# A change to a kernel

A Trainium2 kernel in Tile. Each change is traced through the code before it is run; then its result is given, and at the end why.

## The inputs

From the reference program:

~~~python
D_MODEL = 1024
BATCH = 1
SEQ = 1024
DEPTH = 2
PLE_DIM = 256
HEAD_DIM = 64
DA_HEADS = 4
DA_V = 2 * HEAD_DIM
DA_QK = DA_HEADS * 2 * HEAD_DIM
DA_WIDTH = DA_HEADS * DA_V
MLA_HEADS = 8
MLA_NOPE = 64
MLA_ROPE = 32
MLA_V = 64
MLA_Q_RANK = 256
MLA_KV_RANK = 128
MLA_WIDTH = MLA_HEADS * MLA_V
SW_HEADS = 8
SW_KV_HEADS = 2
SW_GROUP = SW_HEADS // SW_KV_HEADS
SW_WINDOW = 128
SW_WIDTH = SW_HEADS * HEAD_DIM
N_BRANCHES = 3
REL_BUCKETS = 32
REL_MAX_DIST = 128
BIAS_HEADS = DA_HEADS + SW_HEADS
Q_BLOCK = 128
ROPE_THETA = 10000.0
EPS = 1e-6
NEG = -1e30
IN_SIZES = (DA_QK, DA_QK, DA_WIDTH, DA_WIDTH,
            MLA_Q_RANK, MLA_KV_RANK, MLA_ROPE, MLA_WIDTH,
            SW_HEADS * HEAD_DIM, SW_KV_HEADS * HEAD_DIM, SW_KV_HEADS * HEAD_DIM, SW_WIDTH,
            N_BRANCHES * D_MODEL)
IN_TOTAL = sum(IN_SIZES)
kernel_name = "hybrid_diffattn_mla_swa_gated_merge"
_drawn_inputs = setup_inputs
def setup_inputs(seed: int = 0) -> dict:
    key = jax.random.key(seed)
    ks = jax.random.split(key, 24)
    f32 = jnp.float32
    def nrm(k, shape, scale):
        return jax.random.normal(k, shape, f32) * scale
    def gain(k, shape):
        return 1.0 + 0.05 * jax.random.normal(k, shape, f32)
    start = jax.random.randint(ks[2], (BATCH, 1), 0, 4096, dtype=jnp.int32)
    positions = start + jnp.arange(SEQ, dtype=jnp.int32)[None, :]
    return {
        "x": nrm(ks[0], (BATCH, SEQ, D_MODEL), 1.0),
        "p": nrm(ks[1], (DEPTH, BATCH, SEQ, PLE_DIM), 1.0),
        "positions": positions,
        "rel_bias": nrm(ks[3], (REL_BUCKETS, BIAS_HEADS), 0.3),
        "norm_pre": gain(ks[4], (DEPTH, D_MODEL)),
        "norm_post": gain(ks[5], (DEPTH, D_MODEL)),
        "w_in": nrm(ks[6], (DEPTH, D_MODEL, IN_TOTAL), D_MODEL ** -0.5),
        "da_lambda": nrm(ks[7], (DEPTH, 4, HEAD_DIM), 0.1),
        "da_subln": gain(ks[8], (DEPTH, DA_V)),
        "mla_q_norm": gain(ks[9], (DEPTH, MLA_Q_RANK)),
        "mla_w_qb": nrm(ks[10], (DEPTH, MLA_Q_RANK, MLA_HEADS * (MLA_NOPE + MLA_ROPE)), MLA_Q_RANK ** -0.5),
        "mla_kv_norm": gain(ks[11], (DEPTH, MLA_KV_RANK)),
        "mla_w_kvb": nrm(ks[12], (DEPTH, MLA_KV_RANK, MLA_HEADS * (MLA_NOPE + MLA_V)), MLA_KV_RANK ** -0.5),
        "sw_sinks": nrm(ks[13], (DEPTH, SW_HEADS), 0.5),
        "w_br_a": nrm(ks[14], (DEPTH, DA_WIDTH, D_MODEL), DA_WIDTH ** -0.5),
        "w_br_b": nrm(ks[15], (DEPTH, MLA_WIDTH, D_MODEL), MLA_WIDTH ** -0.5),
        "w_br_c": nrm(ks[16], (DEPTH, SW_WIDTH, D_MODEL), SW_WIDTH ** -0.5),
        "w_out": nrm(ks[17], (DEPTH, D_MODEL, D_MODEL), D_MODEL ** -0.5),
        "w_ple_gate": nrm(ks[18], (DEPTH, D_MODEL, D_MODEL), D_MODEL ** -0.5),
        "w_ple_proj": nrm(ks[19], (DEPTH, PLE_DIM, D_MODEL), PLE_DIM ** -0.5),
    }
def setup_inputs(seed=0):
    import zlib
    import numpy as np
    out = dict(_drawn_inputs(seed))
    spreads = {}
    factors = {'mla_q_norm': 6.614, 'mla_kv_norm': 3.902, 'sw_sinks': 8.0}
    for name, (base, spread) in spreads.items():
        noise = np.random.default_rng([zlib.crc32(name.encode()), seed]).standard_normal(out[name].shape)
        drawn = base * np.exp(spread * noise) if base else spread * noise
        out[name] = __import__('jax').numpy.asarray(drawn.astype(out[name].dtype))
    for name, factor in factors.items():
        out[name] = (out[name] * factor).astype(out[name].dtype)
    return out
~~~

## The kernel

This version passes the check below. Parts that the changes do not touch are left out, as marked.

~~~python
import math
from contextlib import ExitStack
import numpy as np
import concourse.bacc as _bacc
import concourse.bass as bass
import concourse.tile as tile
from concourse import mybir
from concourse.bass_utils import run_bass_kernel_spmd
F32 = mybir.dt.float32
F32R = mybir.dt.float32r
I32 = mybir.dt.int32
AF = mybir.ActivationFunctionType
ALU = mybir.AluOpType
AX = mybir.AxisListType
P = 128
S = 1024
D = 1024
DEPTH = 2
KT = D // P
PLE = 256
NEG = -1e30
EPS = 1e-6
FILL = (3, 2, 2, 1, 1, 5, 3)
BANKS = dict(mm=2, av=1, sc=3, tr=2)
OFF = dict(aq=0, ak=512, av=1024, az=1536, bq=2048, bkv=2304, bkr=2432, bz=2464,
           cq=2976, ck=3488, cv=3616, cz=3744, g=4256)
ROPE_INV = (
    1.0, 0.5623413324356079, 0.3162277638912201, 0.17782793939113617,
# ... lines 29 to 31 left out
TWO_PI = (6.283203125, -1.7762184143066406e-05, -5.5631971918046474e-08, -4.298538521657624e-12)
POW20_MOD = (0.3369140625, -8.803496893960983e-05)
PI_BELOW = 3.1415925
MLA_SCALE = 96.0 ** -0.5
def t5_bucket(n):
    if n < 16:
        return n
    return min(16 + int(math.log(n / 16) / math.log(8.0) * 16), 31)
def consts_main():
    c = np.zeros((P, 260), np.float32)
    c[:, 0:128] = np.eye(P, dtype=np.float32)
    q, j = np.arange(P)[:, None], np.arange(P)[None, :]
    c[:, 128:256] = np.where(j > q, np.float32(NEG), np.float32(0.0))
    for p in range(P):
        c[p, 256] = np.float32(ROPE_INV[p % 16])
    return c
class Builder:
    def __init__(self, tc, ctx, io):
        self.tc, self.nc, self.ctx, self.io = tc, tc.nc, ctx, io
        self.n = 0
    def uid(self, s):
        self.n += 1
        return f"{s}_{self.n}"
    def pool(self, name, ctx=None, **kw):
        kw.setdefault("bufs", 1)
        return (ctx or self.ctx).enter_context(self.tc.tile_pool(name=self.uid(name), **kw))
    def copy(self, eng, out, in_, scale=None):
        nc = self.nc
        if eng == "a":
            if scale is None:
                nc.scalar.copy(out, in_)
            else:
                nc.scalar.activation(out, in_, AF.Copy, scale=scale)
        else:
            e = nc.vector if eng == "v" else nc.gpsimd
            if scale is None:
                e.tensor_copy(out, in_)
            else:
                e.tensor_scalar(out, in_, scale, None, ALU.mult)
    def split(self, H, L, src, he="a", le="v", scale=None):
        nc = self.nc
        self.copy(he, H, src, scale)
        h = H.bitcast(F32)
        if scale is None:
            (nc.vector if le == "v" else nc.gpsimd).tensor_tensor(L, src, h, ALU.subtract)
        else:
            nc.vector.scalar_tensor_tensor(L, src, scale, h, ALU.mult, ALU.subtract)
    def keep(self, ins):
        return self.tc.keep_in_program_order(ins)
    def mm(self, ps, terms):
        n = len(terms)
        for i, (w, x) in enumerate(terms):
            self.nc.tensor.matmul(ps, w, x, start=i == 0, stop=i == n - 1)
    def setup(self):
# ... lines 86 to 92 left out
        self.ones = cp.tile([P, P], F32, name="ones")
        nc.vector.memset(self.ones, 1.0)
        self.eps = cp.tile([P, 1], F32, name="eps")
        nc.vector.memset(self.eps, EPS)
        nc.scalar.activation(pe.tile([P, 1], F32, name="root"), self.eps, AF.Sqrt)
        self.x0 = [pe.tile([P, D], F32, tag="x", bufs=8, name=self.uid("x")) for _ in range(8)]
        self.pe = pe
        cm = cp.tile([P, 260], F32, name="cm")
        pre = [cp.tile([P, 8], F32, name=f"pre{l}") for l in range(DEPTH)]
        self.pi = cp.tile([P, P], I32, name="pi")
        self.tb = pe.tile([P, 32, 12], F32, name="tb")
        self.W0 = []
        def load_x(t):
            nc.sync.dma_start(self.x0[t], io["x"][0, t * P:(t + 1) * P, :])
# ... lines 107 to 124 left out
        self.ps = self.pool("psum", space=bass.MemoryType.PSUM)
        self.dr = self.pool("dram", space=bass.MemoryType.DRAM)
        self.xT_d = self.dr.tile([D, S], F32, name="xT_d")
        self.o_d = {(l, b): self.dr.tile([512, S], F32, name=f"o_d{l}{b}")
                    for l in range(DEPTH) for b in "abc"}
        self.g_d = self.dr.tile([3 * D, S], F32, name="g_d")
        self.z_d = {(l, b): self.dr.tile([512, S], F32, name=f"z_d{l}{b}")
                    for l in range(DEPTH) for b in "abc"}
        self.bias_d = self.dr.tile([P, 12 * 384], F32, name="bias_d")
        self.rope_d = self.dr.tile([3, 16, S], F32, name="rope_d")
        self.r_d = {(l, b): self.dr.tile([n, S], F32, name=f"r_d{l}{b}")
                    for l in range(DEPTH) for b, n in (("a", 4), ("b", 8), ("c", 8))}
        self.vecs = [{"pre": pre[l]} for l in range(DEPTH)]
    def setup_vecs(self):
        nc, io, cp = self.nc, self.io, self.cp
        for l in range(DEPTH):
# ... lines 141 to 144 left out
            for nm, src, k in (("subln", io["da_subln"][l], 1), ("qn", io["mla_q_norm"][l], 2),
                               ("kvn", io["mla_kv_norm"][l], 1), ("post", io["norm_post"][l], 8)):
                t = cp.tile([P, k], F32, name=f"{nm}{l}")
# ... lines 148 to 150 left out
    def setup_lambda(self, tp):
        nc, io = self.nc, self.io
        for l in range(DEPTH):
            lm = tp.tile([P, 4, 64], F32, tag="lm", name=f"lm{l}")
# ... lines 155 to 157 left out
            pr = tp.tile([P, 2, 64], F32, tag="pr", name=f"pr{l}")
            lv = lm.rearrange("p (a b) d -> p a b d", b=2)
            nc.gpsimd.tensor_tensor(pr, lv[:, :, 0, :], lv[:, :, 1, :], ALU.mult)
            sm = tp.tile([P, 2], F32, tag="sm", name=f"sm{l}")
# ... lines 162 to 164 left out
            nlam = self.cp.tile([P, 1], F32, name=f"nlam{l}")
# ... lines 166 to 168 left out
            sub = self.cp.tile([P, 1], F32, name=f"sub{l}")
            nc.gpsimd.tensor_scalar(sub, self.vecs[l]["subln"], 1.0 - lam_init, None, ALU.mult)
            self.vecs[l]["sub"] = sub
    def setup_bias(self, tp):
# ... lines 173 to 176 left out
        G = tp.tile([P, 12, 384], F32, name="G")
# ... lines 178 to 186 left out
    def setup_trig(self, tp):
        nc, pi = self.nc, self.pi
        ang, v, k, d1, d0, a1 = (tp.tile([P, P], F32, name=n) for n in
                                 ("ang", "vv", "kk", "d1", "d0", "a1"))
        V = nc.vector
        def rnd(out, in_, step):
            m = 1.5 * 2.0 ** 23 * step
            V.tensor_scalar(out, in_, m, None, ALU.add)
            V.tensor_scalar(out, out, m, None, ALU.subtract)
        def fold(x, dc):
            for d, c in dc:
                V.scalar_tensor_tensor(x, d, -TWO_PI[c], x, ALU.mult, ALU.add)
# ... lines 199 to 218 left out
        tr = tp.tile([P, 3, P], F32, name="trig")
        sn = tp.tile([P, 2, P], F32, name="sincos")
# ... lines 221 to 226 left out
        self.cosT = self.cp.tile([P, 8, 2, 16], F32, name="cosT")
        self.sinT = self.cp.tile([P, 8, 2, 16], F32, name="sinT")
# ... lines 229 to 240 left out
    def load_raw(self, src, pool=None, bufs=2, tag="w"):
        kt, n = src.shape[0] // P, src.shape[1]
        raw = (pool or self.w).tile([P, kt, n], F32, tag=tag + "r", bufs=bufs, name=self.uid("wr"))
        self.nc.sync.dma_start(raw, src.rearrange("(k p) n -> p k n", p=P))
        return raw
    def load_w(self, src, arr=None, le="v", pool=None, bufs=2, tag="w"):
        pool = pool or self.w
        kt, n = src.shape[0] // P, src.shape[1]
        raw = self.W0.pop(0) if self.W0 else self.load_raw(src, pool, bufs, tag)
        if arr is not None:
            return arr(raw)
        H = pool.tile([P, kt, n], F32R, tag=tag + "H", bufs=bufs, name=self.uid("wH"))
        L = pool.tile([P, kt, n], F32R, tag=tag + "L", bufs=bufs, name=self.uid("wL"))
        with self.tc.high_priority():
            self.split(H, L, raw, he="a", le=le)
        return H, L
    def psum(self, tag):
        return self.ps.tile([P, 512], F32, tag=tag, bufs=BANKS[tag],
                            name=self.uid(tag))
    def group(self, ps, kts, stat, mov):
        terms = []
        for kt in range(kts):
            sH, sL = stat(kt)
            mH, mL = mov(kt)
            terms += [(sH, mH), (sH, mL), (sL, mH)]
        n = len(terms)
        for i, (w, x) in enumerate(terms):
            self.nc.tensor.matmul(ps, w, x, start=i == 0, stop=i == n - 1)
            if i % 6 == 5:
                yield
    def unit(self, W, kts, rhs, evac, c0=0, halves=(0, 1), m=P, tag="mm"):
        H, L = W
        for hf in halves:
            ps = self.psum(tag)
            yield from self.group(ps[:m], kts, lambda kt: (H[:, kt, c0:c0 + m], L[:, kt, c0:c0 + m]),
                                  lambda kt: rhs[hf][kt])
            with self.tc.high_priority():
                evac(hf, ps)
            yield
    def big_tiles(self):
        return [[tuple(self.big.tile([P, 512], F32R, tag="big", bufs=32, name=self.uid("big"))
                       for _ in range(2)) for kt in range(KT)] for hf in range(2)]
    def win(self, l, c, n=P):
        return self.io["w_in"][l][:, c:c + n]
    def later(self, *gens, front=False):
        gens = list(gens)
        if front:
            i = 1 if self.fillers and self.fillers[0] is self.started else 0
            self.fillers[i:i] = gens
        else:
            self.fillers += gens
        return gens
    def fill(self, n):
        while n > 0 and self.fillers:
            self.started = self.fillers[0]
            try:
                next(self.fillers[0])
                n -= 1
            except StopIteration:
                self.fillers.pop(0)
    def drain(self, *gens):
        if self.fillers and self.fillers[0] is self.started and self.started not in gens:
            gens = (self.started, *gens)
        for g in gens:
            for _ in g:
                pass
            if g in self.fillers:
                self.fillers.remove(g)
    @staticmethod
    def by_halves(*units):
        for hf in range(2):
            for u in units:
                for _ in range(5):
                    next(u)
        for u in units:
            next(u, None)
    def weave(self, gen, n):
        for _ in gen:
            self.fill(n)
    def sq_add(self, pool, st, src, eng="g"):
        nc = self.nc
        if st is None:
            acc = pool.tile([P, 512], F32, tag="acc", bufs=2, name=self.uid("acc"))
            nc.scalar.activation(acc, src, AF.Square)
            return acc
        sq = pool.tile([P, 512], F32, tag="sq", bufs=2, name=self.uid("sq"))
        nc.scalar.activation(sq, src, AF.Square)
        (nc.gpsimd if eng == "g" else nc.vector).tensor_tensor(st, st, sq, ALU.add)
        return st
    def rstd(self, pool, acc, n):
        nc = self.nc
        ps = self.psum("tr")
# ... lines 333 to 335 left out
        st = pool.tile([P, 4], F32, tag="rs", bufs=2, name=self.uid("rs"))
        nc.scalar.activation(st, ps[:, 0:4], AF.Sqrt, bias=self.eps, scale=1.0 / n)
        nc.vector.reciprocal(st, st)
        dg = pool.tile([P, 4, P], F32, tag="dg", bufs=1, name=self.uid("dg"))
# ... lines 340 to 345 left out
    def norm_split(self, pool, x, w, rs, H, L, he="a", le="v"):
        nc = self.nc
        m = pool.tile([P, 512], F32, tag="m", bufs=2, name=self.uid("m"))
        nc.vector.scalar_tensor_tensor(m, x, w, rs, ALU.mult, ALU.mult)
        self.split(H, L, m, he, le)
    def entry(self):
        nc = self.nc
        w = self.vecs[0]["pre"]
        self.hT = self.big_tiles()
        pl = self.pe
        for hf in range(2):
            xs = self.x0[hf * 4:hf * 4 + 4]
            for x in xs:
                sq = pl.tile([P, D], F32, tag="xsq", bufs=1, name=self.uid("xsq"))
                st = pl.tile([P, 2], F32, tag="xst", bufs=4, name=self.uid("xst"))
                nc.scalar.activation(sq, x, AF.Square, accum_out=st[:, 0:1])
                nc.scalar.activation(st[:, 0:1], st[:, 0:1], AF.Sqrt, bias=self.eps, scale=1.0 / D)
                nc.vector.reciprocal(st[:, 1:2], st[:, 0:1])
                nc.vector.tensor_scalar(x, x, st[:, 1:2], None, ALU.mult)
            for kt in range(KT):
                ps = self.psum("sc" if kt % 2 else "tr")
                for t in range(4):
                    self.nc.tensor.transpose(ps[:, t * P:(t + 1) * P], xs[t][:, kt * P:(kt + 1) * P],
                                        self.ident)
                H, L = self.hT[hf][kt]
                wk = w[:, kt:kt + 1]
                nc.scalar.activation(H, ps, AF.Copy, scale=wk)
                nc.vector.scalar_tensor_tensor(L, ps, wk, H.bitcast(F32), ALU.mult, ALU.subtract)
    def z_unit(self, l, b, j):
        W = self.load_w(self.win(l, OFF[b + "z"] + j * P))
        def evac(hf, ps):
            st = self.zp.tile([P, 512], F32, tag="zs", bufs=2, name=self.uid("zs"))
            self.copy("a", st, ps)
            self.nc.sync.dma_start(
                self.z_d[l, b][j * P:(j + 1) * P, hf * 512:(hf + 1) * 512], st)
        yield from self.unit(W, KT, self.hT, evac)
    def g_unit(self, l, bi, j):
        W = self.load_w(self.win(l, OFF["g"] + bi * D + j * P))
        def evac(hf, ps):
            st = self.zp.tile([P, 512], F32, tag="zs", bufs=2, name=self.uid("zs"))
            self.copy("a", st, ps)
            r0 = bi * D + j * P
            self.nc.sync.dma_start(self.g_d[r0:r0 + P, hf * 512:(hf + 1) * 512], st)
        yield from self.unit(W, KT, self.hT, evac)
    def stack_q(self, pool, l, c, tiles):
        W = self.load_w(self.win(l, c))
        def evac(hf, ps):
            sl = slice(hf * 512, hf * 512 + 512)
            for m in range(2):
                self.split(tiles[m][0:64, sl], tiles[m][64:128, sl], ps[m * 64:m * 64 + 64], scale=0.125)
        yield from self.unit(W, KT, self.hT, evac)
    def stack_k(self, pool, l, c, tiles, swapped):
        W = self.load_w(self.win(l, c))
        def evac(hf, ps):
            sl = slice(hf * 512, hf * 512 + 512)
            for m in range(2):
                self.split(tiles[m][0:64, sl], tiles[m][64:128, sl], ps[m * 64:m * 64 + 64])
                self.nc.sync.dma_start(swapped[m][0:64, sl].bitcast(F32), tiles[m][64:128, sl].bitcast(F32))
                self.nc.sync.dma_start(swapped[m][64:128, sl].bitcast(F32), tiles[m][0:64, sl].bitcast(F32))
        yield from self.unit(W, KT, self.hT, evac)
    def rows_q(self, pool, l, c, tiles):
        W = self.load_w(self.win(l, c))
        def evac(hf, ps):
            sl = slice(hf * 512, hf * 512 + 512)
            for m in range(2):
                a, b = slice(m * 64, m * 64 + 64), slice(64 - m * 64, 128 - m * 64)
                self.split(tiles[m][a, sl], tiles[m][b, sl], ps[a], scale=0.125)
        yield from self.unit(W, KT, self.hT, evac)
    def rows_k(self, pool, l, c, tiles, low):
        W = self.load_w(self.win(l, c))
        def evac(hf, ps):
            sl = slice(hf * 512, hf * 512 + 512)
            for m in range(2):
                a, b = slice(m * 64, m * 64 + 64), slice(64 - m * 64, 128 - m * 64)
                self.split(tiles[m][a, sl], low[a, sl], ps[a])
                self.nc.sync.dma_start(tiles[m][b, sl].bitcast(F32), tiles[m][a, sl].bitcast(F32))
        yield from self.unit(W, KT, self.hT, evac)
    def v_unit(self, pool, l, c, put):
        W = self.load_w(self.win(l, c))
        def evac(hf, ps):
            vT = pool.tile([P, 512], F32, tag="vT", bufs=1, name=self.uid("vT"))
            self.copy("a", vT, ps)
            tr = self.psum("tr")
            for t in range(4):
                self.nc.tensor.transpose(tr[:, t * P:(t + 1) * P], vT[:, t * P:(t + 1) * P], self.ident)
            put(hf, tr.rearrange("p (t d) -> p t d", t=4))
        yield from self.unit(W, KT, self.hT, evac)
    def put_rows(self, pool, l, b, R):
        n = R.shape[1]
        tr = self.psum("tr")
        self.nc.tensor.transpose(tr[:n, 0:P], R, self.ident)
        rt = self.zp.tile([n, P], F32, tag="rt", name=self.uid("rt"))
        self.nc.vector.tensor_copy(rt, tr[:n, 0:P])
        self.nc.sync.dma_start(self.r_d[l, b].rearrange("h (i p) -> (h i) p", p=P), rt)
    def wt_tiles(self, pool, bufs=2):
        return tuple(pool.tile([P, 512], F32R, tag=t, bufs=bufs, name=self.uid(t)) for t in ("wtH", "wtL"))
    def diag_tiles(self, pool):
        self.diag = [tuple(pool.tile([P, 512], F32R, name=self.uid("wd")) for _ in range(2))
                     for _ in range(2)]
        for t in self.diag:
            for x in t:
                self.nc.gpsimd.memset(x[:, 0:P].bitcast(F32), 0.0)
    def sw(self, l):
        nc = self.nc
        with ExitStack() as ctx:
            pl = self.pool("sw", ctx)
            sink = pl.tile([P, 8], F32, name=self.uid("sink"))
            nc.gpsimd.dma_start(sink, self.io["sw_sinks"][l:l + 1, :].to_broadcast([P, 8]))
            bias = pl.tile([P, 8, 256], F32, name=self.uid("swb"))
            nc.gpsimd.dma_start(bias, self.bias_ap(4, 8))
            pe = self.pool("swe", ctx, side="right")
            kA = [pe.tile([P, S], F32R, name=self.uid("kA")) for _ in range(2)]
            qs = [pe.tile([P, S], F32R, name=self.uid("q")) for _ in range(2)]
            kB = [pl.tile([P, S], F32R, name=self.uid("kB")) for _ in range(2)]
            qs += [pl.tile([P, S], F32R, name=self.uid("q")) for _ in range(6)]
            Vp = pl.tile([P, 2, 2, 4, P], F32R, name=self.uid("Vp"))
            self.sums = pl.tile([P, 8, 8], F32, name=self.uid("sums"))
            R = pl.tile([P, 8, 8], F32, name=self.uid("R"))
            def put(hf, tr):
                for g in range(2):
                    self.split(Vp[:, g, hf, :, 0:64], Vp[:, g, hf, :, 64:128],
                               tr[:, :, g * 64:(g + 1) * 64])
            self.by_halves(self.stack_k(pl, l, OFF["ck"], kA, kB),
                           self.stack_q(pl, l, OFF["cq"], qs[0:2]))
            self.drain(self.stack_q(pl, l, OFF["cq"] + P, qs[2:4]))
            self.drain(self.v_unit(pl, l, OFF["cv"], put))
            rest = self.later(self.stack_q(pl, l, OFF["cq"] + 2 * P, qs[4:6]),
                              self.stack_q(pl, l, OFF["cq"] + 3 * P, qs[6:8]), front=True)
            late = None
            for g in range(2):
                if g == 1:
                    self.drain(*rest)
                    if not l:
                        self.setup_vecs()
                        self.setup_lambda(pl)
                        self.setup_trig(pl)
                for i in range(8):
                    t = self.sw_tile(l, pl, g, i, bias, sink, qs, kA[g], kB[g], Vp)
                    next(t)
                    self.fill(FILL[0])
# ... lines 486 to 493 left out
    def sw_tile(self, l, pl, g, i, bias, sink, qs, kA, kB, Vp):
        nc = self.nc
        v = self.vecs[l]
        k0 = 0 if i else P
        w = 256 - k0
        nk = w // P
        pss, mx = [], pl.tile([P, 4], F32, tag="mx", bufs=4, name=self.uid("mx"))
        for c in range(2):
            ps = self.psum("sc").rearrange("p (h k) -> p h k", h=2)
            for hh in range(2):
                q = qs[g * 4 + c * 2 + hh][:, i * P:(i + 1) * P]
                sl = slice((i - 1) * P + k0, (i + 1) * P)
                self.mm(ps[:, hh, k0:], [(q, kA[:, sl]), (q, kB[:, sl])])
            h0 = g * 4 + c * 2
            nc.vector.tensor_tensor(ps[:, :, k0:], ps[:, :, k0:], bias[:, h0:h0 + 2, k0:], ALU.add)
            nc.vector.tensor_reduce(mx[:, 2 * c:2 * c + 2], ps[:, :, k0:], AX.X, ALU.max)
            pss.append(ps)
        sk = sink[:, g * 4:g * 4 + 4]
        st = pl.tile([P, 3, 4], F32, tag="st", bufs=4, name=self.uid("st"))
# ... lines 513 to 517 left out
        e = pl.tile([P, 4, 256], F32, tag="e", bufs=3, name=self.uid("e"))
        for h in range(4):
            nc.scalar.activation(e[:, h, k0:], pss[h // 2][:, h % 2, k0:], AF.Exp,
                                 bias=nm[:, h:h + 1], accum_out=sm[:, h:h + 1])
        nc.vector.tensor_tensor(self.sums[:, g * 4:g * 4 + 4, i], sm, es, ALU.add)
        yield
        terms = []
        for kk in range(nk):
            tr = self.psum("tr")
            for h in range(4):
                self.nc.tensor.transpose(tr[:, h * P:(h + 1) * P], e[:, h, k0 + kk * P:k0 + (kk + 1) * P],
                                    self.ident)
            H, L = self.wt_tiles(pl, 3)
            self.split(H, L, tr)
            t = i - nk + 1 + kk
            vp = Vp[:, g, t // 4, t % 4, :]
            terms += [(vp, H), (vp, L)]
        av = self.psum("sc" if i % 2 else "av")
        self.mm(av, terms)
        o = self.fold_halves(pl, av, 512)
        nc.sync.dma_start(
            self.o_d[l, "c"][g * 256:(g + 1) * 256, i * P:(i + 1) * P].rearrange("(h d) q -> d h q", d=64),
            o.rearrange("p (h q) -> p h q", h=4))
    def fold_halves(self, pl, av, n):
        lo = self.zp.tile([64, n], F32, tag="o", bufs=2, name=self.uid("lo"))
        self.copy("a", lo, av[64:128, :n])
        self.nc.vector.tensor_tensor(lo, av[0:64, :n], lo, ALU.add)
        return lo
    def bias_ap(self, h0, n):
        b = self.bias_d
        return bass.AP(tensor=b.tensor, offset=b.offset + h0 * 384 + 127,
                       ap=[[12 * 384 - 1, P], [384, n], [1, 256]])
    @staticmethod
    def chunks(n):
        if n <= 512:
            return [(0, n)]
        a = max(n - 512, 256)
        return [(0, a), (a, n - a)]
    def rows(self, pl, n, terms, near, sums):
        nc = self.nc
        ch = self.chunks(n)
        st = pl.tile([P, 2], F32, tag="st", bufs=8, name=self.uid("st"))
        pss = []
        for c, (k0, w) in enumerate(ch):
            ps = self.psum("sc")
            self.mm(ps[:, :w], [(q, k[:, k0:k0 + w]) for q, k in terms])
            near(ps, k0, w)
            nc.vector.tensor_reduce(st[:, c:c + 1], ps[:, :w], AX.X, ALU.max, negate=len(ch) == 1)
            pss.append(ps)
        if len(ch) == 2:
            nc.vector.tensor_reduce(st[:, 0:1], st[:, 0:2], AX.X, ALU.max, negate=True)
        e = pl.tile([P, S], F32, tag="e", bufs=4, name=self.uid("e"))
        for c, (k0, w) in enumerate(ch):
            nc.scalar.activation(e[:, k0:k0 + w], pss[c][:, :w], AF.Exp, bias=st[:, 0:1],
                                 accum_out=sums[:, c:c + 1])
        return e
    def two(self, pss, qs, ks, low, at=(0, 1)):
        nc = self.nc
        for ps, q, k in zip(pss, qs, ks):
            nc.tensor.matmul(ps, q, k, start=True, stop=False)
        for ps, q, m in zip(pss, qs, at):
            a = slice(m * 64, m * 64 + 64)
            nc.tensor.matmul(ps, q[a], low[a], start=False, stop=True)
    def two_rows(self, pl, n, qs, kA, kL, near, sums):
        nc = self.nc
# ... lines 583 to 586 left out
        w = ch[0][1]
        pss = [[self.psum("sc")] for _ in range(2)]
        sts = [pl.tile([P, 2], F32, tag="st", bufs=8, name=self.uid("st")) for _ in range(2)]
        self.two([p[0][:, :w] for p in pss], qs, [x[:, :w] for x in kA], kL[:, :w])
        for m in range(2):
            near(pss[m][0], 0, w)
            nc.vector.tensor_reduce(sts[m][:, 0:1], pss[m][0][:, :w], AX.X, ALU.max, negate=len(ch) == 1)
        for m in range(2):
            st = sts[m]
            if len(ch) == 2:
                k0, w1 = ch[1]
                ps = self.psum("sc")
                a = slice(m * 64, m * 64 + 64)
                self.mm(ps[:, :w1], [(qs[m], kA[m][:, k0:n]), (qs[m][a], kL[a, k0:n])])
                near(ps, k0, w1)
                nc.vector.tensor_reduce(st[:, 1:2], ps[:, :w1], AX.X, ALU.max)
                nc.vector.tensor_reduce(st[:, 0:1], st[:, 0:2], AX.X, ALU.max, negate=True)
                pss[m].append(ps)
            e = pl.tile([P, S], F32, tag="e", bufs=4, name=self.uid("e"))
            for c, (k0, w) in enumerate(ch):
                nc.scalar.activation(e[:, k0:k0 + w], pss[m][c][:, :w], AF.Exp, bias=st[:, 0:1],
                                     accum_out=sums[m][:, c:c + 1])
            pss[m], ps, out = None, None, [e]
            del e
            yield out.pop()
    def weighted(self, pl, ws, b, vterms):
        nc = self.nc
        terms = []
        av = self.av = self.psum("av")
        self.square_sums(av)
        def add(last):
            for i, (w, x) in enumerate(terms):
                self.nc.tensor.matmul(av[:, 0:256], w, x, start=self.first and not i,
                            stop=last and i == len(terms) - 1)
            self.first = self.first and not terms
            terms.clear()
        self.first = True
        for kp in range(b + 1):
            tr = self.psum("tr")
            if kp == b:
                self.diag.reverse()
            H, L = self.diag[0] if kp == b else self.wt_tiles(pl)
            for a in range(2):
                kt = 2 * kp + 1 - a
                for q in range(2):
                    if kt <= 2 * b + q:
                        self.nc.tensor.transpose(tr[:, (2 * a + q) * P:(2 * a + q + 1) * P],
                                       ws[q][:, kt * P:(kt + 1) * P], self.ident)
            z = P if kp == b else 0
            self.split(H[:, z:], L[:, z:], tr[:, z:])
            add(False)
            for a in (1, 0):
                kt = 2 * kp + 1 - a
                terms += vterms(kt, H[:, a * 256:(a + 1) * 256], L[:, a * 256:(a + 1) * 256])
            yield
        add(True)
    def square_sums(self, ps):
        if self.squares:
            sq, ms = self.squares
            for q in range(2):
                self.nc.tensor.matmul(ps[:, 256 + q:257 + q], sq[:, q * P:(q + 1) * P],
                                      self.ones[:, 0:1], start=True, stop=True)
            self.nc.vector.tensor_copy(ms, ps[:, 256:258])
            self.squares = None
    def da(self, l):
        nc = self.nc
        v = self.vecs[l]
        with ExitStack() as ctx:
            pl = self.pool("da", ctx)
            bias = pl.tile([P, 4, 256], F32, name=self.uid("dab"))
            nc.sync.dma_start(bias, self.bias_ap(0, 4))
            heads = []
            self.diag_tiles(pl)
            s0 = pl.tile([P, 4, 8], F32, name=self.uid("s0"))
            ms = pl.tile([P, 4, 8], F32, name=self.uid("ms"))
            self.s0, self.ms = s0, ms
            def prep(h):
                t = {}
                for nm in ("q", "kA"):
                    t[nm] = [pl.tile([P, S], F32R, tag=f"{nm}{m}", bufs=2, name=self.uid(nm))
                             for m in range(2)]
                t["kL"] = pl.tile([P, S], F32R, tag="kL", bufs=2, name=self.uid("kL"))
                for nm in ("VH", "VL"):
                    t[nm] = pl.tile([P, 8, P], F32R, tag=nm, bufs=2, name=self.uid(nm))
                def put(hf, tr):
                    sl = slice(hf * 4, hf * 4 + 4)
                    self.split(t["VH"][:, sl], t["VL"][:, sl], tr)
                heads.append(t)
                return (self.rows_k(pl, l, OFF["ak"] + h * P, t["kA"], t["kL"]),
                        self.rows_q(pl, l, OFF["aq"] + h * P, t["q"]),
                        self.v_unit(pl, l, OFF["av"] + h * P, put))
            for g in prep(0):
                self.weave(g, 1)
            late = iter(())
            for h in range(4):
                nxt = []
                for b in range(4):
                    late = self.da_block(l, pl, h, b, heads[h], bias, late)
                    if not b and h < 3:
                        nxt = self.later(*prep(h + 1), front=True)
                self.drain(*nxt)
            self.weave(late, FILL[1])
            self.square_sums(self.psum("av"))
            f = lambda t: t.rearrange("p h i -> p (h i)")
            s0, ms = f(s0), f(ms)
            nc.vector.reciprocal(s0, s0)
            nc.vector.tensor_tensor(ms, ms, s0, ALU.mult)
            nc.vector.tensor_tensor(ms, ms, s0, ALU.mult)
            nc.scalar.activation(ms, ms, AF.Sqrt, bias=self.eps, scale=1.0 / P)
            nc.vector.reciprocal(ms, ms)
            nc.vector.tensor_tensor(ms, ms, s0, ALU.mult)
            self.put_rows(pl, l, "a", ms)
            self.fill(FILL[6])
    def da_block(self, l, pl, h, b, t, bias, late):
# ... lines 701 to 703 left out
        for i in (2 * b, 2 * b + 1):
            n = (i + 1) * P
            es = []
            def near(ps, k0, w):
                a = max(n - 256, k0)
                if a < k0 + w:
                    nc.vector.tensor_tensor(ps[:, a - k0:w], ps[:, a - k0:w],
                                            bias[:, h, a - n + 256:k0 + w - n + 256], ALU.add)
            sm = pl.tile([P, 6], F32, tag="sm", bufs=4, name=self.uid("sm"))
            two = self.two_rows(pl, n, [x[:, i * P:(i + 1) * P] for x in t["q"]], t["kA"], t["kL"],
                                near, [sm[:, 0:2], sm[:, 2:4]])
            es.append(next(two))
            next(late, None)
            self.fill(FILL[2])
# ... lines 718 to 734 left out
        def vterms(kt, H, L):
            return [(t["VH"][:, kt], H), (t["VH"][:, kt], L), (t["VL"][:, kt], H)]
        def rest():
            yield from self.weighted(pl, ws, b, vterms)
            o = self.zp.tile([P, 256], F32, tag="o", bufs=2, name=self.uid("o"))
            av = self.av
            self.copy("a", o, av[:, :256])
            sq = pl.tile([P, 256], F32, tag="sq", bufs=2, name=self.uid("sq"))
            nc.scalar.activation(sq, av[:, :256], AF.Square)
            self.squares = sq, self.ms[:, h, 2 * b:2 * b + 2]
            nc.sync.dma_start(self.o_d[l, "a"][h * P:(h + 1) * P, b * 256:(b + 1) * 256], o)
        return rest()
    def mla(self, l):
        nc, io = self.nc, self.io
        v = self.vecs[l]
        with ExitStack() as ctx:
            pl = self.pool("mla", ctx)
            kH = [pl.tile([P, S], F32R, name=self.uid("kH")) for _ in range(2)]
            kL = [pl.tile([P, S], F32R, name=self.uid("kL")) for _ in range(2)]
            cq = [[tuple(pl.tile([P, 512], F32R, name=self.uid("cq")) for _ in range(2))
                   for _ in range(2)] for _ in range(2)]
            ckv = [[tuple(pl.tile([P, 512], F32R, name=self.uid("ckv")) for _ in range(2))]
                   for _ in range(2)]
            tq = pl.tile([P, S], F32, name=self.uid("tq"))
# ... lines 759 to 767 left out
            sums = pl.tile([P, 8, 8, 2], F32, name=self.uid("sums"))
            nc.gpsimd.memset(sums, 0.0)
            self.sums = sums
            def prep(h):
                def arr(raw):
                    H = self.w.tile([P, 2, P], F32R, tag="wH", bufs=2, name=self.uid("wH"))
                    L = self.w.tile([P, 2, P], F32R, tag="wL", bufs=2, name=self.uid("wL"))
                    with self.tc.high_priority():
                        for d0, s0, n in ((0, 0, 96), (96, 80, 16), (112, 64, 16)):
                            self.split(H[:, :, d0:d0 + n], L[:, :, d0:d0 + n], raw[:, :, s0:s0 + n])
                    return H, L
                W = self.load_w(io["mla_w_qb"][l][:, h * 96:(h + 1) * 96], arr)
                qH, qL = (pq.tile([P, S], F32R, tag=t, bufs=2, name=self.uid(t)) for t in ("qH", "qL"))
                def evac_q(hf, ps):
                    sl = slice(hf * 512, hf * 512 + 512)
                    m = pq.tile([P, 512], F32, tag="m", bufs=1, name=self.uid("m"))
                    nc.vector.tensor_tensor(m, ps, tq[:, sl], ALU.mult)
                    self.split(qH[:, sl], qL[:, sl], m)
                yield from self.unit(W, 2, cq, evac_q)
                heads.setdefault(h, {})["q"] = qH, qL
            def prep_kv(h):
                u = h % 2
                vp = pl.tile([P, 8, P], F32R, tag="vp", bufs=2, name=self.uid("vp"))
                def evac_kv(hf, ps):
                    sl = slice(hf * 512, hf * 512 + 512)
                    vT = pl.tile([P, 512], F32, tag="vT", name=self.uid("vT"))
                    self.copy("a", vT, ps)
                    self.split(kH[u][0:64, sl], kL[u][0:64, sl], vT[0:64], le="g")
                    tr = self.psum("tr")
                    for t in range(4):
                        self.nc.tensor.transpose(tr[:, t * 64:(t + 1) * 64], vT[64:128, t * P:(t + 1) * P],
                                            self.ident[64:128, 64:128])
                    t4 = slice(hf * 4, hf * 4 + 4)
                    self.split(vp[:, t4, 0:64], vp[:, t4, 64:128],
                               tr[:, 0:256].rearrange("p (t d) -> p t d", t=4))
                W = self.load_w(io["mla_w_kvb"][l][:, h * P:(h + 1) * P])
# ... lines 804 to 818 left out
            R = pl.tile([P, 8, 8], F32, name=self.uid("R"))
# ... lines 820 to 822 left out
    def mla_entry(self, l, p2, kH, kL, cq, ckv):
        nc = self.nc
        v = self.vecs[l]
        N = 416
        WH = p2.tile([P, KT, N], F32R, name=self.uid("WH"))
        WL = p2.tile([P, KT, N], F32R, name=self.uid("WL"))
        for c in range(4):
            sl = slice(2 * c, 2 * c + 2)
            raw = self.w.tile([P, 2, N], F32, tag="wr", bufs=2, name=self.uid("wr"))
# ... lines 832 to 835 left out
        for hf in range(2):
            raws = []
            st = p2.tile([P, 2, 4], F32, tag="st", bufs=2, name=self.uid("st"))
            for t in range(4):
# ... lines 840 to 844 left out
                r = p2.tile([P, 512], F32, tag="raw", bufs=5, name=self.uid("raw"))
                nc.vector.tensor_copy(r[:, :N], ps[:, :N])
                sq = p2.tile([P, 256], F32, tag="sq", bufs=2, name=self.uid("sq"))
# ... lines 848 to 851 left out
                rot = p2.tile([P, 2, 32], F32, tag="rot", bufs=2, name=self.uid("rot"))
# ... lines 853 to 866 left out
            for j in range(4):
# ... lines 868 to 870 left out
                if j < 3:
                    H, L = cq[hf][j] if j < 2 else ckv[hf][0]
# ... lines 873 to 879 left out
    def mla_block(self, l, pl, h, b, q, k, vp, late):
        nc = self.nc
        ws = []
        for i in (2 * b, 2 * b + 1):
            n = (i + 1) * P
            def near(ps, k0, w):
                if k0 + w == n:
                    nc.vector.tensor_tensor(ps[:, w - P:w], ps[:, w - P:w], self.cmask, ALU.add)
# ... lines 888 to 893 left out
        def vterms(kt, H, L):
            return [(vp[:, kt], H), (vp[:, kt], L)]
        def rest():
            yield from self.weighted(pl, ws, b, vterms)
            o = self.fold_halves(pl, self.av, 256)
            nc.sync.dma_start(self.o_d[l, "b"][h * 64:(h + 1) * 64, b * 256:(b + 1) * 256], o)
        return rest()
    def merge(self, l):
        nc, io = self.nc, self.io
        v = self.vecs[l]
        with ExitStack() as ctx:
            pl = self.pool("merge", ctx)
            y = [[pl.tile([P, 512], F32, name=self.uid("y")) for _ in range(KT)] for _ in range(2)]
            while self.fillers:
                self.drain(self.fillers[0])
            for bi, b in enumerate("abc"):
                if b == "b":
                    og = [[tuple(self.big.tile([P, 512], F32R, tag="big", bufs=32, name=self.uid("og"))
                                 for _ in range(2)) for _ in range(4)] for _ in range(2)]
                else:
                    og = [[tuple(pl.tile([P, 512], F32R, tag=t, bufs=8, name=self.uid(t))
# ... lines 915 to 920 left out
                for j in range(KT):
                    if j % 2 == 0:
                        W = self.load_w(io["w_br_" + b][l][:, j * P:(j + 2) * P])
                    r0 = bi * D + j * P
                    s = pl.tile([P, S], F32, tag="sig", bufs=4, name=self.uid("sig"))
                    nc.sync.dma_start(s, self.g_d[r0:r0 + P, :])
                    nc.scalar.activation(s, s, AF.Sigmoid)
                    def evac(hf, ps):
                        yy, sh = y[hf][j], s[:, hf * 512:(hf + 1) * 512]
                        if b == "a":
                            nc.vector.tensor_tensor(yy, ps, sh, ALU.mult)
                            return
                        nc.vector.tensor_tensor(sh, ps, sh, ALU.mult)
                        if b == "b":
                            nc.gpsimd.tensor_tensor(yy, sh, yy, ALU.add)
                        else:
                            nc.vector.tensor_tensor(yy, sh, yy, ALU.add)
                            self.split(*self.yT[hf][j], yy)
                    for hf in range(2):
                        tag = ("mm", "sc", "tr", "mm", "sc", "tr", "sc")[(16 * bi + 2 * j + hf) % 7]
                        self.drain(self.unit(W, 4, og, evac, c0=(j % 2) * P, halves=(hf,), tag=tag))
    def gated(self, l, pl, b, hf, j, out):
        nc = self.nc
        src = (slice(j * P, (j + 1) * P), slice(hf * 512, (hf + 1) * 512))
        o = pl.tile([P, 512], F32, tag="o", bufs=3, name=self.uid("o"))
        z = pl.tile([P, 512], F32, tag="z", bufs=3, name=self.uid("z"))
        nc.sync.dma_start(o, self.o_d[l, b][src])
        nc.sync.dma_start(z, self.z_d[l, b][src])
        rb = pl.tile([P, 512], F32, tag="rb", bufs=3, name=self.uid("rb"))
        rd, ns = self.r_d[l, b], 1 if b == "a" else 2
        for a in range(ns):
            nc.sync.dma_start(
                rb[a * P // ns:(a + 1) * P // ns],
                rd[j * ns + a:j * ns + a + 1, src[1]].to_broadcast([P // ns, 512]))
        sg = pl.tile([P, 512], F32, tag="sg", bufs=3, name=self.uid("sg"))
        nc.scalar.activation(sg, z, AF.Sigmoid)
        nc.gpsimd.tensor_tensor(sg, sg, z, ALU.mult)
        if b == "a":
            nc.vector.scalar_tensor_tensor(o, o, self.vecs[l]["sub"], rb, ALU.mult, ALU.mult)
        else:
            nc.gpsimd.tensor_tensor(o, o, rb, ALU.mult)
        nc.vector.tensor_tensor(o, o, sg, ALU.mult)
        self.split(*out, o)
    def tail(self, l):
        nc, io = self.nc, self.io
        v = self.vecs[l]
        with ExitStack() as ctx:
            pl = self.pool("tail", ctx)
            pT = [[tuple(pl.tile([P, 512], F32R, name=self.uid("pT")) for _ in range(2))
                   for _ in range(2)] for _ in range(2)]
            def load_p(hf):
                pt = pl.tile([P, 4, PLE], F32, tag="pt", name=self.uid("pt"))
                nc.sync.dma_start(
                    pt, io["p"][l, 0, hf * 512:(hf + 1) * 512, :].rearrange("(t p) d -> p t d", p=P))
                for kt in range(2):
                    tr = self.psum("tr")
                    for t in range(4):
                        self.nc.tensor.transpose(tr[:, t * P:(t + 1) * P], pt[:, t, kt * P:(kt + 1) * P],
                                            self.ident)
                    self.split(*pT[hf][kt], tr)
            xn = [[pl.tile([P, 512], F32, name=self.uid("xn")) for _ in range(KT)] for _ in range(2)]
            xnT = self.big_tiles()
            c2 = ctx.enter_context(ExitStack())
            px = self.pool("tailx", c2, side="right")
            for hf in range(2):
                acc, xs = None, []
                if not l:
                    for t in range(4):
                        x = px.tile([P, D], F32, tag="x", bufs=4, name=self.uid("x"))
# ... lines 990 to 992 left out
                for j in range(KT):
                    W = self.load_w(io["w_out"][l][:, j * P:(j + 1) * P], le="v")
                    def evac(h_, ps):
                        nonlocal acc
                        nc.vector.tensor_copy(xn[hf][j], ps)
                        acc = self.sq_add(pl, acc, ps, "v" if j == KT - 1 else "g")
# ... lines 999 to 1002 left out
                for j in range(KT):
                    x = xn[hf][j]
                    if l:
                        xo = px.tile([P, 512], F32, tag="xo", bufs=3, name=self.uid("xo"))
# ... lines 1007 to 1021 left out
            def put_out(hf, j):
                for t in range(4):
                    tr = self.psum("tr")
                    for kk in range(4):
                        self.nc.tensor.transpose(tr[:, kk * P:(kk + 1) * P],
                                       xn[hf][j + kk][:, t * P:(t + 1) * P], self.ident)
                    ot = pl.tile([P, 512], F32, tag="ot", bufs=4, name=self.uid("ot"))
                    self.copy("av"[t % 2], ot, tr)
                    r0 = hf * 512 + t * P
                    nc.sync.dma_start(io["out"][r0:r0 + P, j * P:(j + 4) * P], ot)
                    yield
            for hf in range(2):
                acc = None
                for j in range(KT):
                    if j % 4 == 0:
                        Wp = self.load_w(io["w_ple_proj"][l][:, j * P:(j + 4) * P], pool=pl, tag="p", bufs=1)
                    W = self.load_w(io["w_ple_gate"][l][:, j * P:(j + 1) * P], le="v")
                    x = xn[hf][j]
                    sg = pl.tile([P, 512], F32, tag="sg", bufs=2, name=self.uid("sg"))
                    def evac_p(h_, ps):
                        self.pp = ps
                    def evac_g(h_, ps):
                        nc.scalar.activation(sg, ps, AF.Sigmoid)
# ... lines 1045 to 1081 left out
def program(tc, **io):
    with ExitStack() as ctx:
        Builder(tc, ctx, io).build()
NAMES = ("x", "p", "positions", "rel_bias", "norm_pre", "norm_post", "w_in", "da_lambda", "da_subln",
         "mla_q_norm", "mla_w_qb", "mla_kv_norm", "mla_w_kvb", "sw_sinks", "w_br_a", "w_br_b", "w_br_c",
         "w_out", "w_ple_gate", "w_ple_proj")
def kernel(**inputs):
    arrays = {n: np.ascontiguousarray(np.asarray(inputs[n])) for n in NAMES}
    arrays["cm"] = consts_main()
    nc = _bacc.Bacc("TRN2", target_bir_lowering=False, num_devices=1)
    io = {n: nc.dram_tensor(n, a.shape, mybir.dt.from_np(a.dtype), kind="ExternalInput").ap()
          for n, a in arrays.items()}
    io["out"] = nc.dram_tensor("out_0_dram", (S, D), F32, kind="ExternalOutput").ap()
    with tile.TileContext(nc) as tc:
        program(tc, **io)
    r = run_bass_kernel_spmd(nc, [arrays], core_ids=[0])
    return r.results[0]["out_0_dram"].reshape(1, S, D)
~~~

## The check

Each version is built for the chip and then run in the instruction-level simulator with its race detector on. The run must end, and the outputs must be finite and agree with the reference within bounds. A version can fail by a data race, a semaphore race, a deadlock, NaN or inf, wrong values, a read of memory that it has not written, or a refusal by the build. The simulator fills memory that was never written with NaN and refuses most reads of bytes that still belong to an earlier tile. Tile gives a tile its slot at its first write; tiles of one tag take their slots in the order in which the code first writes them, while other ready work may be reordered; a deadlock over slots is found when the kernel is built. The race detector takes semaphore waits and drains, with what follows from them, as order. Queue order serves between TensorE's matmuls and transposes, except in the row-tile case below; on another engine it does not order a compute instruction's write after an earlier compute instruction's read, whatever the distance. It also counts as data races, when nothing orders them, two engines on one PSUM bank and 32-partition quadrant, reads included; two matmuls from different row tiles of one tiling mode into one bank and quadrant; and two Pool instructions in which different Q7 cores both read or both write the same 16 partitions, the cores being counted from each operand's start partition. A wait on an engine's compute instruction covers its earlier compute instructions. Most reads of SBUF or PSUM bytes last written under another tensor's name are refused, padding included.

## Change 1, to the kernel above

~~~diff
--- before.py
+++ after.py
@@ -392,33 +392,19 @@
         def evac(hf, ps):
             sl = slice(hf * 512, hf * 512 + 512)
             for m in range(2):
-                self.split(tiles[m][0:64, sl], tiles[m][64:128, sl], ps[m * 64:m * 64 + 64], scale=0.125)
+                a, b = slice(m * 64, m * 64 + 64), slice(64 - m * 64, 128 - m * 64)
+                self.split(tiles[m][a, sl], tiles[m][b, sl], ps[a], scale=0.125)
         yield from self.unit(W, KT, self.hT, evac)
-    def stack_k(self, pool, l, c, tiles, swapped):
-        W = self.load_w(self.win(l, c))
-        def evac(hf, ps):
-            sl = slice(hf * 512, hf * 512 + 512)
-            for m in range(2):
-                self.split(tiles[m][0:64, sl], tiles[m][64:128, sl], ps[m * 64:m * 64 + 64])
-                self.nc.sync.dma_start(swapped[m][0:64, sl].bitcast(F32), tiles[m][64:128, sl].bitcast(F32))
-                self.nc.sync.dma_start(swapped[m][64:128, sl].bitcast(F32), tiles[m][0:64, sl].bitcast(F32))
-        yield from self.unit(W, KT, self.hT, evac)
-    def rows_q(self, pool, l, c, tiles):
+    def stack_k(self, pool, l, c, tiles, low, both=False):
         W = self.load_w(self.win(l, c))
         def evac(hf, ps):
             sl = slice(hf * 512, hf * 512 + 512)
             for m in range(2):
                 a, b = slice(m * 64, m * 64 + 64), slice(64 - m * 64, 128 - m * 64)
-                self.split(tiles[m][a, sl], tiles[m][b, sl], ps[a], scale=0.125)
-        yield from self.unit(W, KT, self.hT, evac)
-    def rows_k(self, pool, l, c, tiles, low):
-        W = self.load_w(self.win(l, c))
-        def evac(hf, ps):
-            sl = slice(hf * 512, hf * 512 + 512)
-            for m in range(2):
-                a, b = slice(m * 64, m * 64 + 64), slice(64 - m * 64, 128 - m * 64)
-                self.split(tiles[m][a, sl], low[a, sl], ps[a])
-                self.nc.sync.dma_start(tiles[m][b, sl].bitcast(F32), tiles[m][a, sl].bitcast(F32))
+                lo = low[m] if both else low
+                self.split(tiles[m][a, sl], lo[a, sl], ps[a])
+                for t in (tiles[m], lo) if both else (tiles[m],):
+                    self.nc.sync.dma_start(t[b, sl].bitcast(F32), t[a, sl].bitcast(F32))
         yield from self.unit(W, KT, self.hT, evac)
     def v_unit(self, pool, l, c, put):
         W = self.load_w(self.win(l, c))
@@ -465,7 +451,7 @@
                 for g in range(2):
                     self.split(Vp[:, g, hf, :, 0:64], Vp[:, g, hf, :, 64:128],
                                tr[:, :, g * 64:(g + 1) * 64])
-            self.by_halves(self.stack_k(pl, l, OFF["ck"], kA, kB),
+            self.by_halves(self.stack_k(pl, l, OFF["ck"], kA, kB, both=True),
                            self.stack_q(pl, l, OFF["cq"], qs[0:2]))
             self.drain(self.stack_q(pl, l, OFF["cq"] + P, qs[2:4]))
             self.drain(self.v_unit(pl, l, OFF["cv"], put))
@@ -498,12 +484,15 @@
         w = 256 - k0
         nk = w // P
         pss, mx = [], pl.tile([P, 4], F32, tag="mx", bufs=4, name=self.uid("mx"))
+        pair = [self.psum("sc").rearrange("p (h k) -> p h k", h=2) for c in range(2)]
+        sl = slice((i - 1) * P + k0, (i + 1) * P)
+        for x in range(2):
+            hs = [(c, (x + c) % 2) for c in range(2)]
+            self.two([pair[c][:, hh, k0:] for c, hh in hs],
+                     [qs[g * 4 + c * 2 + hh][:, i * P:(i + 1) * P] for c, hh in hs],
+                     [kA[:, sl]] * 2, kB[:, sl], [hh for _, hh in hs])
         for c in range(2):
-            ps = self.psum("sc").rearrange("p (h k) -> p h k", h=2)
-            for hh in range(2):
-                q = qs[g * 4 + c * 2 + hh][:, i * P:(i + 1) * P]
-                sl = slice((i - 1) * P + k0, (i + 1) * P)
-                self.mm(ps[:, hh, k0:], [(q, kA[:, sl]), (q, kB[:, sl])])
+            ps = pair[c]
             h0 = g * 4 + c * 2
             nc.vector.tensor_tensor(ps[:, :, k0:], ps[:, :, k0:], bias[:, h0:h0 + 2, k0:], ALU.add)
             nc.vector.tensor_reduce(mx[:, 2 * c:2 * c + 2], ps[:, :, k0:], AX.X, ALU.max)
@@ -672,8 +661,8 @@
                     sl = slice(hf * 4, hf * 4 + 4)
                     self.split(t["VH"][:, sl], t["VL"][:, sl], tr)
                 heads.append(t)
-                return (self.rows_k(pl, l, OFF["ak"] + h * P, t["kA"], t["kL"]),
-                        self.rows_q(pl, l, OFF["aq"] + h * P, t["q"]),
+                return (self.stack_k(pl, l, OFF["ak"] + h * P, t["kA"], t["kL"]),
+                        self.stack_q(pl, l, OFF["aq"] + h * P, t["q"]),
                         self.v_unit(pl, l, OFF["av"] + h * P, put))
             for g in prep(0):
                 self.weave(g, 1)
~~~

### Trace

1. The diff, hunk by hunk.
- Hunk 1: `stack_q` takes the body of `rows_q` (H on partitions `a`, L on `b`). The old `stack_k`, `rows_q` and `rows_k` go. The new `stack_k` is `rows_k` plus `both`, which indexes `low[m]` and adds a second copy DMA. It touches `qs`, `kA`, `kB`, `t["q"]`, `t["kA"]`, `t["kL"]` and the "mm" banks.
- Hunk 2: `sw` calls `stack_k(..., kA, kB, both=True)`.
- Hunk 3: `sw_tile` takes both "sc" tiles first as `pair`, issues the score matmuls through `two` in two rounds `x`, then runs the bias add and max.
- Hunk 4: `prep` in `da` calls the merged functions with `both=False`.

2. Hunk 4. With `both=False`, `lo = low` and the loop runs over `(tiles[m],)`, so the one DMA is `tiles[m][b, sl]` from `tiles[m][a, sl]`. These are the instructions of `rows_k`. The new `stack_q` matches `rows_q` line for line, so the `da` path is unchanged.

3. New layouts in `sw`. For m=0, a=0:64 and b=64:128. For m=1, a=64:128 and b=0:64.
- `qs[0]` is [H; L] and `qs[1]` is [L; H]. Each `stack_q` call fills a pair (`qs[0:2]`, `qs[2:4]`, ...), so the parity of the index equals m.
- `kA[m][a]` gets H of kv head m and `kB[m][a]` gets its L. The two DMAs copy a to b, giving `kA[m]` = [H; H] and `kB[m]` = [L; L].
- Is every byte written under its own name before it is read? The split writes 64 partitions and the DMA the other 64, for hf=0 (columns 0:512) and hf=1 (512:1024). All four tiles are fully covered. Source and destination of each DMA are disjoint partition ranges of one tile, and Tile orders them after the split.
- The removed swap DMAs carried the matmuls' waits on `kB`. Tile now draws those waits from the new split and DMA.

4. Are the split operands legal? For m=1, `scalar_tensor_tensor(L, src, scale, h, ...)` has `src = ps[64:128]` in PSUM, `h = tiles[1][64:128]` in SBUF and the output on 0:64. That is one PSUM input and one SBUF input, so no two SBUF inputs start in different quadrants. In `stack_k`, `tensor_tensor(lo[a], ps[a], h)` has all operands on a. ScalarE and VectorE both read the "mm" bank, but L reads `h`, which the ScalarE copy writes, so the VectorE instruction waits for it.

5. The arithmetic in `two`. The head index is `g*4 + c*2 + hh`, of parity hh, and `at` is `[hh ...]`.
- First matmul: `q` (128 rows) against `kA` = [H; H] gives qH·kH + qL·kH for either parity.
- Second matmul: `q[a]` with a = hh*64 : hh*64+64 is qH for both parities, and `low[a]` is kL. It adds qH·kL.
- The old sum also held qL·kL, a product of two residuals, which `group` drops as well.
- Shapes: i=0 has k0=128, `sl` = 0:128 and outputs [128, 128]. i=3 has `sl` = 256:512 and outputs [128, 256]. i=7 has `sl` = 768:1024. All lie within S, and both operands of the second matmul start on the same partition, 0 or 64.

6. Do the written-bits hold? Each `pair[c]` is one bank, with hh=0 on columns 0:256 and hh=1 on 256:512. Issue order for one tile:
- x=0, `hs` = [(0,0), (1,1)]: M1 bank A hh0 start; M2 bank B hh1 start; M3 bank A hh0, rows 0:64, accumulate; M4 bank B hh1, rows 64:128, accumulate.
- x=1, `hs` = [(0,1), (1,0)]: M5 bank A hh1 start; M6 bank B hh0 start; M7 bank A hh1, rows 64:128; M8 bank B hh0, rows 0:64.
- The Trainium skill, page "PSUM — Partial Sum Buffer", states that a first matmul clears the bits of its whole bank but not the data, and that matmuls start and complete in program order. M5 clears bank A's bits after M3 has closed the hh0 group, and nothing accumulates on hh0 afterwards. M6 follows M4 in the same way. M7 and M8 find the bits set by M5 and M6.
- This needs M3 before M5 in the queue. Both write the tile `pair[0]`, one bank, and Tile tracks same-bank pairs within a tensor, giving two TensorE instructions queue order.

7. Do different row tiles write one bank? This is the new hazard.
- Bank A receives M3 (row tile at 0) and M7 (row tile at 64), both of 64 rows by 128 columns. Bank B receives M4 (row tile 64) and M8 (row tile 0). All cover the four quadrants.
- The Trainium skill, page "PSUM — Partial Sum Buffer", warns that different row tiles may not access one bank at the same time and that software must synchronise them. The check counts two such matmuls of one tiling mode as a race.
- Adjacent pairs are kept apart by `(x + c) % 2`: M3 and M4 go to banks A and B, as do M7 and M8. In `two_rows` each bank sees a single row tile, `a` of its own m. Here each bank sees both.
- What lies between M3 and M7? M5, a full 128-row matmul into the same bank. M3 and M5 are of different tiling modes, so the clause on one tiling mode does not cover them and queue order serves. The same holds for M5 and M7. Followed link by link, M3 precedes M5 and M5 precedes M7. A matmul over all 128 rows occupies both row tiles, so with in-order start and completion it separates the two half-row matmuls. M6 does this for M4 and M8.
- No semaphore stands between M3 and M7, since no other engine touches `pair` until all eight are issued. Whether the detector credits the chain through M5 or judges M3 and M7 as a bare pair, the Trainium skill does not say. The stated order includes what follows from other orders, which favours the chain.

8. Reuse of "sc" slots across tiles. A bank whose last matmul was a half-row one is read by the Exp activations and then released. The next user opens with a full-row start matmul that waits on that release, so a semaphore separates the half-row writes of successive tiles.

9. Can "sc" deadlock with `bufs=3`? Per tile the first writes are `pair[0]` (M1), `pair[1]` (M2) and, for odd i, `av`, as before. M2 now comes before bank A is finished, so two slots are needed together. The old code already held both banks until the Exp loop, because the statistics tile `st` follows both `tensor_reduce` writes of `mx`. A pair is released by its own Exp instructions, which of this tile's matmuls need only M1 to M8. An `av` slot is released by `fold_halves`, which needs no later score. Lines 486 to 493 and 513 to 517 are left out.

10. Space. No SBUF tile is added and PSUM stays at 2+1+3+2 = 8 banks. The VectorE bias add now follows M7 or M8 on its bank, as a read of what they wrote.

11. Weighing. Layouts, coverage, written-bits and values close on printed lines. The riskiest new access is M7 against M3 in bank A, and M8 against M4 in bank B. The closing line is `nc.tensor.matmul(ps, q, k, start=True, stop=False)` of round x=1, which puts a full-row matmul between them in each bank. If that chain is not credited, the first fault would be a PSUM race on every schedule. The forecast is a pass, with that race as the main alternative.

Verdict before the run: it passes the check (chance of passing: 60 in 100).

### Result

The version failed with a data race.

~~~text
PsumBankConflict: PSUM bank conflict (core 0): PE WRITE(sc_124_671) and the earlier PE WRITE(sc_124_671) both use PSUM bank 3, partitions 0-31, and nothing orders them: the earlier instruction is PE instruction #263 and engine PE is only synchronized with PE instructions through #232. PSUM collision: two Tensor Engine matmuls from different row tiles (stationary operands at SBUF partitions 0 and 64, tiling mode 64x128) write the same PSUM bank quadrant (partitions 0-127 and 0-127) without ordering. The PE array runs different row tiles of one tiling mode concurrently; on trn2 this is NRT error 1004 (PSUM_COLLISION) at 4 or more fp32 columns per matmul and silently wrong sums at 1-2 columns.
Prior Instruction I-675 :  PE Matmult out=[dt.float32@sc_124_671_set+128:[[512, 128], [1, 128]]] in=[dt.float32r@kB_90_385_set:[[1024, 64], [1, 128]], dt.float32r@q_88_383_set:[[1024, 64], [1, 128]]] start_tensor_calc=False stop_tensor_calc=True tile_size=(64, 128) tile_position=(0, 0) 
Current Instruction I-679 :  PE Matmult out=[dt.float32@sc_124_671_set+384:[[512, 128], [1, 128]]] in=[dt.float32r@kB_90_385_set+65536:[[1024, 64], [1, 128]], dt.float32r@q_89_384_set+65536:[[1024, 64], [1, 128]]] start_tensor_calc=False stop_tensor_calc=True tile_size=(64, 128) tile_position=(64, 0)  update:S[PE_49]+=7
~~~

## Trying a fix

Step 7 named this pair and trusted the full-row matmul between. I-675 (row tile 0, columns 128 on) and I-679 (row tile 64, columns 384 on) share bank 3; PE synchronisation stops at #232, before #263. The repair is to give each bank one row tile: bank by head parity.

~~~diff
--- before.py
+++ after.py
@@ -487,14 +487,15 @@
         pair = [self.psum("sc").rearrange("p (h k) -> p h k", h=2) for c in range(2)]
         sl = slice((i - 1) * P + k0, (i + 1) * P)
-        for x in range(2):
-            hs = [(c, (x + c) % 2) for c in range(2)]
-            self.two([pair[c][:, hh, k0:] for c, hh in hs],
-                     [qs[g * 4 + c * 2 + hh][:, i * P:(i + 1) * P] for c, hh in hs],
-                     [kA[:, sl]] * 2, kB[:, sl], [hh for _, hh in hs])
         for c in range(2):
-            ps = pair[c]
             h0 = g * 4 + c * 2
-            nc.vector.tensor_tensor(ps[:, :, k0:], ps[:, :, k0:], bias[:, h0:h0 + 2, k0:], ALU.add)
-            nc.vector.tensor_reduce(mx[:, 2 * c:2 * c + 2], ps[:, :, k0:], AX.X, ALU.max)
+            self.two([pair[m][:, c, k0:] for m in range(2)],
+                     [qs[h0 + m][:, i * P:(i + 1) * P] for m in range(2)],
+                     [kA[:, sl]] * 2, kB[:, sl])
+        bh = bias.rearrange("p (c m) k -> p c m k", m=2)
+        mh = mx.rearrange("p (c m) -> p c m", m=2)
+        for m in range(2):
+            ps = pair[m]
+            nc.vector.tensor_tensor(ps[:, :, k0:], ps[:, :, k0:], bh[:, g * 2:g * 2 + 2, m, k0:], ALU.add)
+            nc.vector.tensor_reduce(mh[:, :, m], ps[:, :, k0:], AX.X, ALU.max)
             pss.append(ps)
         sk = sink[:, g * 4:g * 4 + 4]
@@ -507,5 +508,5 @@
         e = pl.tile([P, 4, 256], F32, tag="e", bufs=3, name=self.uid("e"))
         for h in range(4):
-            nc.scalar.activation(e[:, h, k0:], pss[h // 2][:, h % 2, k0:], AF.Exp,
+            nc.scalar.activation(e[:, h, k0:], pss[h % 2][:, h // 2, k0:], AF.Exp,
                                  bias=nm[:, h:h + 1], accum_out=sm[:, h:h + 1])
         nc.vector.tensor_tensor(self.sums[:, g * 4:g * 4 + 4, i], sm, es, ALU.add)
~~~

Both half-row matmuls of `pair[0]` now use row tile 0 and both of `pair[1]` row tile 64; reuse of a slot waits for the Exp reads. Banks, slots and first-write order stay. The new risk is the head permutation: strided bias and `mx` views and the Exp index must agree, and they do on printed lines. Left-out lines 513 to 517 likely use `mx` in head order only. A pass is likely. Chance of passing: 88 in 100.

The patched version passed the check.

The run confirms that the check passes with each bank held to one row tile; the patched version was not run on a chip. The patch cures the fault, in `pair[1]` as well, with no added wait, and gives up no part of the change. The permuted bias, `mx` and Exp indices passed together; none was tested alone. The forecast guessed at lines 513 to 517, which are left out.

## Why change 1 failed

The rule comes from the check: queue order serves between TensorE's matmuls and transposes, except across row tiles, where two row tiles of one tiling mode need a semaphore wait or an explicit drain, or separate banks or quadrants. Before the change `sw_tile` issued full-row matmuls through `mm`, so the question did not arise there, and `two` was protected by `two_rows`, where each bank sees one row tile.

An overlap of the two writes would raise error 1004 on a chip at 128 columns; whether the full-row matmul in between prevents the overlap was not run.

The trace in hindsight. Step 7 found the pair, M3 and M7, and then leaned towards order: "The stated order includes what follows from other orders, which favours the chain." That misreads the check. The words "with what follows from them" attach to semaphore waits and drains. Queue order is granted separately and withdrawn across row tiles, so a chain of queue order through M5 earns nothing. The step itself recorded "No semaphore stands between M3 and M7", which already meets the check's condition for a race.

"With in-order start and completion it separates the two half-row matmuls" was also assumed: matmuls that start and complete in order can still overlap.

Step 11 therefore named as closing line a `start=True` matmul that closes nothing. The patched version needs no such chain, since each bank of `pair` sees one row tile.

Step 9 stated as fact that `st` holds the Exp loop back until both writes of `mx`; the printed lines place `st` after the loop that writes `mx`, but how `nm` depends on `mx` stands in lines 513 to 517, which are left out.

To carry over. When a change adds matmuls over fewer than 128 rows of the array, list for each PSUM bank the start partitions of the operands that write it. Two row tiles of one tiling mode in one bank and quadrant need a semaphore wait or an explicit drain between them, or separate banks or quadrants; the check does not count a full-row matmul queued in between as order.
